# A change to a kernel

A Trainium2 kernel in raw Bass. Each change is traced through the code before it is run; then its result is given, and at the end why.

## The inputs

From the reference program:

~~~python
D_MODEL = 1024
BATCH = 1
SEQ = 128
DEPTH = 1
DEC_BATCH = 1
DEC_SEQ = 512
PAST_LEN = 128
GRID_W = 64
POS_BASE = 10000.0
N_DIR = 2
CONV_W = 4
LN_EPS = 1e-5
RMS_EPS = 1e-6
H_A = 4
DK_A = 128
DV_A = 128
QK_A = H_A * DK_A
W_A = H_A * DV_A
QKV_A = 2 * QK_A + W_A
CHUNK_A = 64
W_B = 512
NB_B = 4
BW_B = W_B // NB_B
LRU_C = 8.0
H_C = 4
DK_C = 128
DV_C = 128
QK_C = H_C * DK_C
W_C = H_C * DV_C
CHUNK_C = 64
N_GROUPS = 4
E_PER_GROUP = 8
N_EXPERTS = N_GROUPS * E_PER_GROUP
TOP_K = 2
D_EXPERT = 256
DN_ALPHA = (2 * DEPTH) ** 0.25
DN_BETA = (8 * DEPTH) ** -0.25
IN_SIZES = (QKV_A, W_B, W_A, N_DIR * H_A, N_DIR * H_A, W_B, QK_C, QK_C, W_C, W_C, N_DIR * H_C, N_DIR * H_C, 3 * D_MODEL)
N_IN = sum(IN_SIZES)
kernel_name = 'hybrid_bidir_deltanet_rglru_mlstm_hmoe_step'
~~~

The reference program's inputs, by name, type and shape:

~~~text
x_prompt: float32 [1, 128, 1024]
x_sample: float32 [1, 512, 1024]
state_delta: float32 [1, 1, 2, 4, 128, 128]
state_lru: float32 [1, 1, 2, 512]
state_mlstm_C: float32 [1, 1, 2, 4, 128, 128]
state_mlstm_n: float32 [1, 1, 2, 4, 128]
state_mlstm_m: float32 [1, 1, 2, 4]
c: float32 [1, 1024]
c_ctx: float32 [1024]
w_mod: float32 [1, 1024, 6144]
b_mod: float32 [1, 6144]
w_in: float32 [1, 1024, 8224]
conv_a: float32 [1, 4, 1536]
delta_a_log: float32 [1, 2, 4]
delta_dt_bias: float32 [1, 2, 4]
delta_norm: float32 [1, 128]
conv_b_w: float32 [1, 4, 512]
conv_b_b: float32 [1, 512]
lru_wa: float32 [1, 2, 4, 128, 128]
lru_ba: float32 [1, 2, 512]
lru_wx: float32 [1, 2, 4, 128, 128]
lru_bx: float32 [1, 2, 512]
lru_lambda: float32 [1, 2, 512]
mlstm_bi: float32 [1, 2, 4]
mlstm_bf: float32 [1, 2, 4]
mlstm_norm: float32 [1, 512]
w_pa: float32 [1, 512, 1024]
w_pb: float32 [1, 512, 1024]
w_pc: float32 [1, 512, 1024]
w_out: float32 [1, 1024, 1024]
ln1_g: float32 [1, 1024]
ln1_b: float32 [1, 1024]
ln2_g: float32 [1, 1024]
ln2_b: float32 [1, 1024]
w_rg: float32 [1, 1024, 4]
b_rg: float32 [1, 4]
w_re: float32 [1, 1024, 32]
b_re: float32 [1, 32]
w_e1: float32 [1, 32, 1024, 256]
w_e3: float32 [1, 32, 1024, 256]
w_e2: float32 [1, 32, 256, 1024]
~~~

## The kernel

This version passes the check below. Parts that the changes do not touch are left out, as marked.

~~~python
import math
import concourse.bass as bass
from concourse import mybir
F32 = mybir.dt.float32
I32 = mybir.dt.int32
ALU = mybir.AluOpType
ACT = mybir.ActivationFunctionType
AX = mybir.AxisListType.X
P = 128
D = 1024
KD = D // P
T_CTX, T_LAT = 128, 512
T = T_CTX + T_LAT
# ... lines 14 to 18 left out
NG, EPG = 4, 8
NE = NG * EPG
# ... lines 21 to 25 left out
C_ID, C_TRI, C_ONE, C_NEG, C_SU, C_IOTA, C_COL = 0, 128, 384, 512, 768, 896, 1536
C_TOK1, C_TOKP = C_COL + 8, C_COL + 16
C_SEL = C_COL + 24
N_CONST = C_COL + 32
# ... lines 30 to 36 left out
def tok(tt):
    return slice(tt * P, tt * P + P)
def ctok(tt):
    lo = 0 if tt == 0 else LAT + (tt - 1) * P
    return slice(lo, lo + P)
N_BLOCK = 10
N_MOD = 12
class Steps:
    def __init__(self, nc, name, labels):
        self.sem = nc.alloc_semaphore(name)
# ... lines 47 to 49 left out
    def step(self, *label):
        self.n += 1
        assert self.at[label] == self.n, (label, self.at[label], self.n)
        return self.sem
    def after(self, *label):
        return self.at[label]
# ... lines 56 to 60 left out
    def after(self, *label, turn):
        return (turn + 1) * self.count + self.at[label]
def program(nc, A, O, stop=99):
# ... lines 64 to 73 left out
    bank = [nc.alloc_psum_tensor(f"bank{i}", [P, 512], F32) for i in range(8)]
    def bc(ap, *shape):
        return ap.to_broadcast(list(shape))
    def heads(ap, n=HD):
        return ap.rearrange("p (h i) -> p h i", h=H)
    cst = sb("cst", [P, N_CONST])
# ... lines 80 to 92 left out
    ident = cst[:, C_ID:C_ID + P]
    tri = [cst[:, C_TRI + P * d:C_TRI + P * d + P] for d in range(2)]
    ones = cst[:, C_ONE:C_ONE + P]
    neg = [cst[:, C_NEG + P * d:C_NEG + P * d + P] for d in range(2)]
    col = lambda c: cst[:, c:c + 1]
    ring = sb("ring", [P, RING, 4096])
    landed = [nc.alloc_semaphore(f"block_landed{i}") for i in range(RING)]
    used = nc.alloc_semaphore("mod_half_used")
    stored = nc.alloc_semaphore("stored")
# ... lines 102 to 115 left out
    def mod_columns(pe, out, rows4):
        for j in range(4):
            mm = pe.matmul(out[:, 2 * j:2 * j + 2], rows4[:, P * j:P * j + P], cst[:, C_SEL:C_SEL + 2], start=True, stop=True)
        return mm
    base0 = cursor[0]
    x_sb = sb("x_sb", [P, NT, D])
    pos_r = sb("pos_r", [P, NT - 1, D // 2])
    pos_c = sb("pos_c", [P, D // 2])
# ... lines 124 to 135 left out
    got_cst = nc.alloc_semaphore("got_constants")
    got_lev = nc.alloc_semaphore("got_levels")
    got_x = [nc.alloc_semaphore(f"got_x{i}") for i in range(NT)]
    got_pos = nc.alloc_semaphore("got_pos")
    got_mod = [nc.alloc_semaphore(f"got_mod{i}") for i in range(4)]
    got_ws = nc.alloc_semaphore("got_w_small")
# ... lines 142 to 149 left out
    with nc.Block("ln1", no_gpsimd_drain=True) as block:
        @block.sync
        def _(sp):
            sp.dma_start(cond_in[:], A["cond"]).then_inc(got_cst, 16)
            sp.dma_start(vec[:], A["vecs"]).then_inc(got_cst, 16)
            sp.dma_start(cst[:, 0:P], A["consts"][:, 0:P]).then_inc(got_cst, 16)
            sp.dma_start(cst[:, C_COL:], A["consts"][:, C_COL:]).then_inc(got_cst, 16)
            for t in range(NT):
                sp.dma_start(x_sb[:, t, :], A["xs"][(t - 1) * P:t * P, :] if t else A["xp"]).then_inc(got_x[t], 16)
                if t == 0:
                    sp.dma_start(pos_c[:], A["pos"][0:P, D // 2:]).then_inc(got_pos, 16)
                    sp.dma_start(pos_r[:], A["pos"][:, 0:D // 2].rearrange("(t p) d -> p t d", p=P)).then_inc(got_pos, 16)
# ... lines 162 to 166 left out
            sp.dma_start(cst[:, P:C_COL], A["consts"][:, P:C_COL]).then_inc(got_lev, 16)
# ... lines 168 to 188 left out
        def _(dve):
# ... lines 190 to 194 left out
            for t in range(NT):
                dve.wait_ge(got_x[t], 16)
                if t:
                    if t == 1:
                        dve.wait_ge(got_pos, 32)
                    lo, hi = x_sb[:, t, 0:D // 2], x_sb[:, t, D // 2:]
# ... lines 201 to 213 left out
            for q in range(2):
                dve.wait_ge(ps.sem, ps.after("columns", 2 + q))
                for m in (q, 2 + q):
                    dve.scalar_tensor_tensor(modc[:, 4 * m:4 * m + 4, :], bank[7][:, 8 * m:8 * m + 8].rearrange("p (j c) -> p j c", c=2), 0.5,
                                             bc(vec[:, V_BMOD + 4 * m:V_BMOD + 4 * m + 4].unsqueeze(2), P, 4, 2),
# ... lines 219 to 290 left out
    got_half = nc.alloc_semaphore("got_mod_half")
    got_half2 = nc.alloc_semaphore("got_mod_half2")
    got_lru = nc.alloc_semaphore("got_w_lru")
# ... lines 294 to 339 left out
    with nc.Block("proj1", no_gpsimd_drain=True) as block:
# ... lines 341 to 505 left out
        def _(dve):
# ... lines 507 to 515 left out
            dve.tensor_tensor(spx[:, 0:40].rearrange("p (t s) -> p t s", s=8), smg[:, :, 8:16],
                              bc(row[:, R_DT:R_DT + 8].unsqueeze(1), P, NT, 8), ALU.add).then_inc(v1.step("sm", 1), 1)
            dve.tensor_tensor(spx[:, 40:80].rearrange("p (t s) -> p t s", s=8), smg[:, :, 24:32],
                              bc(row[:, R_BF:R_BF + 8].unsqueeze(1), P, NT, 8), ALU.add).then_inc(v1.step("sm", 2), 1)
            dve.tensor_tensor(smg[:, :, 16:24], smg[:, :, 16:24],
                              bc(row[:, R_BI:R_BI + 8].unsqueeze(1), P, NT, 8), ALU.add).then_inc(v1.step("sm", 3), 1)
# ... lines 522 to 528 left out
            dve.scalar_tensor_tensor(smg[:, :, 8:16], spx[:, 0:40].rearrange("p (t s) -> p t s", s=8), -1.0,
                                     bc(ea[:].unsqueeze(1), P, NT, 8), ALU.mult, ALU.mult).then_inc(v1.step("sm", 7), 1)
# ... lines 531 to 576 left out
            def scan(d, b):
# ... lines 578 to 585 left out
                for i, (lo, hi, init) in enumerate(((0, P, 0.0), (P, T, h0))):
                    sl = slice(lo, hi) if d == 0 else slice(hi - 1, lo - 1 if lo else None, -1)
# ... lines 588 to 599 left out
            def mod_column(m):
                dve.wait_ge(p1.sem, p1.after("columns", m))
                dve.scalar_tensor_tensor(modc[:, 4 * m:4 * m + 4, :], bank[7 if m < 9 else 6][:, 0:8].rearrange("p (m c) -> p m c", c=2), 0.5,
                                         bc(vec[:, V_BMOD + 4 * m:V_BMOD + 4 * m + 4].unsqueeze(2), P, 4, 2),
# ... lines 604 to 669 left out
    rows_sent = nc.alloc_semaphore("decay_rows_sent")
    got_g = [nc.alloc_semaphore(f"got_decay_rows{t}") for t in range(NT)]
    got_r = [nc.alloc_semaphore(f"got_decays_again{d}") for d in range(2)]
    got_s = nc.alloc_semaphore("got_delta_state")
    got_n = nc.alloc_semaphore("got_n_blocks")
    n_sent = nc.alloc_semaphore("n_blocks_sent")
    x_sent = nc.alloc_semaphore("x_blocks_sent")
    got_d = [nc.alloc_semaphore(f"got_inverse{b}") for b in range(2)]
    got_z, got_o = nc.alloc_semaphore("got_z_block"), nc.alloc_semaphore("got_o_block")
# ... lines 679 to 711 left out
    for g in range(NT):
        more = g + 1 < NT
        lp += pair("qk", g) + pair("u", g) + ([("f5", g + 1)] if more else []) + pair("kdu", g) + ([("x5", g + 1)] if more else []) + pair("o", g)
        lp += pair("dT", g + 1) + [("f6", g + 1)] + pair("ks", g + 1) + [("x6", g + 1)] if more else []
        la += pair("egb", g) + pair("qdec", g) + pair("u", g) + ([("f5", g + 1)] + pair("vb", g + 1) + pair("kd", g + 1)
                                                                 + pair("dT", g + 1) + [("f6", g + 1)] if more else [])
        lv += pair("B", g) + pair("qd", g) + pair("qkm", g) + sil("a", g) + pair("s", g) + ([("x5", g + 1)] if more else []) + sil("b", g) + pair("o", g)
        lv += (pair("w", g + 1) + [("x6", g + 1)] if more else []) + sil("c", g)
# ... lines 720 to 736 left out
    with nc.Block("delta", no_gpsimd_drain=True) as block:
        @block.sync
        def _(sp):
# ... lines 740 to 752 left out
            for t in range(NT):
# ... lines 754 to 756 left out
                for r in range(4):
                    b = slice(BS * r, BS * r + BS)
# ... lines 759 to 772 left out
            def load_inverse(g):
# ... lines 774 to 777 left out
                for d in range(2):
                    t = tile_of(g, d)
                    for r in range(4):
                        b = slice(BS * r, BS * r + BS)
                        src = (x_dram if d else xt_dram)[d, t].rearrange("h r i j -> r i h j")[r]
                        sp.dma_start(heads(dt_[g % 2][d][:])[b, :, b], src).then_inc(got_d[g % 2], 16)
                    for r in ((1, 3) if d else (0, 2)):
                        b = slice(BS * r, BS * r + BS)
# ... lines 786 to 808 left out
        def _(pe):
# ... lines 810 to 956 left out
            for g in range(NT):
                more = g + 1 < NT
# ... lines 959 to 971 left out
                if more:
# ... lines 973 to 984 left out
                if more:
# ... lines 986 to 992 left out
                if more:
# ... lines 994 to 1035 left out
        def _(act):
# ... lines 1037 to 1126 left out
            for g in range(NT):
                more = g + 1 < NT
# ... lines 1129 to 1139 left out
                if more:
                    fold("f5", g + 1)
                evac("b", g)
                if more:
                    weigh(g + 1)
                evac("c", g)
                if more:
# ... lines 1147 to 1182 left out
        def _(dve):
# ... lines 1184 to 1236 left out
            for i in range(1, BS - 1):
# ... lines 1238 to 1241 left out
                dve.tensor_tensor(t_, bc(xb[0:NB, :, i + 1:BS, i:i + 1], NB, 2, n, i), bc(xb[0:NB, :, i:i + 1, 0:i], NB, 2, n, i),
# ... lines 1243 to 1287 left out
            for g in range(NT):
                more = g + 1 < NT
# ... lines 1290 to 1316 left out
                if more:
# ... lines 1318 to 1329 left out
                if more:
# ... lines 1331 to 1336 left out
                dve.scalar_tensor_tensor(o_, o_, vec[:, V_DN:V_DN + 1], heads(orms[:, t, :]), ALU.mult, ALU.mult).then_inc(v3.step("on", t), 1)
                dve.wait_ge(v3.sem, v3.after("on", t))
# ... lines 1339 to 1357 left out
    w_out = nc.alloc_sbuf_tensor_at("w_out", [P, KD, D], F32, offset=stage2_keep)
    cursor[0] = max(cursor[0], stage2_keep + KD * D * 4)
# ... lines 1360 to 1376 left out
    rows = nc.alloc_sbuf_tensor_at("rows", [P, 4, 2, D], F32, offset=rows_off)
    mrd = nc.dram_tensor("mod_rows", (64, P), F32, kind="Internal").ap()
    got_c = nc.alloc_semaphore("got_mlstm_state")
    got_ab = [nc.alloc_semaphore(f"got_ab{i}") for i in range(3)]
    got_wc = [nc.alloc_semaphore(f"got_c{i}") for i in range(3)]
    got_wo = nc.alloc_semaphore("got_w_out")
    got_rows = nc.alloc_semaphore("got_mod_rows")
    mod_sent = nc.alloc_semaphore("mod_rows_sent")
# ... lines 1385 to 1398 left out
    p7 = Steps(nc, "merge_ab_tensor", [(x, i) for i in range(AB) for x in ("gate", "proj")])
    a7 = Steps(nc, "merge_ab_scalar", [("sg", i, x) for i in range(AB) for x in ("ctx", "lat")])
    v7 = Steps(nc, "merge_ab_vector", [x for i in range(AB) for x in [("ctx", i), ("lat", i)] + ([("sum", i)] if i % 2 else [])])
    p8c = Steps(nc, "merge_c_tensor", [("gate", 0)] + [x for j in range(KD) for x in ([("gate", j + 1)] if j + 1 < KD else []) + [("proj", j)]])
# ... lines 1403 to 1416 left out
    with nc.Block("mlstm", no_gpsimd_drain=True) as block:
# ... lines 1418 to 1467 left out
        def _(pe):
            def hd(t, h):
                return t[:, P * h:P * h + P]
            def gate(i):
# ... lines 1472 to 1480 left out
                mm.then_inc(p7.step("gate", i), 1)
# ... lines 1482 to 1497 left out
            for g in range(NT):
                for d in range(2):
# ... lines 1500 to 1503 left out
                    for h in range(H):
                        mm = pe.matmul(hd(qb(d), h), bc(aa[:, d, tile_of(g, d), h:h + 1], P, P), ident, start=True, stop=True)
# ... lines 1506 to 1515 left out
                gate(2 * g)
# ... lines 1517 to 1541 left out
                gate(2 * g + 1)
# ... lines 1543 to 1560 left out
            for i in range(LOOP, AB):
                gate(i)
# ... lines 1563 to 1569 left out
            def gate_c(j):
# ... lines 1571 to 1582 left out
                mm.then_inc(p8c.step("gate", j), 1)
# ... lines 1584 to 1599 left out
        def _(act):
            def squash(i):
                act.wait_ge(p7.sem, p7.after("gate", i))
# ... lines 1603 to 1606 left out
            for g in range(NT):
# ... lines 1608 to 1619 left out
                for d in range(2):
# ... lines 1621 to 1623 left out
                    for h in range(H):
                        hs = slice(P * h, P * h + P)
# ... lines 1626 to 1632 left out
            for j in range(KD):
                s_ = j % 2
                act.wait_ge(p8c.sem, p8c.after("gate", j))
# ... lines 1636 to 1642 left out
        def _(dve):
# ... lines 1644 to 1674 left out
            for g in range(NT):
                for d in range(2):
                    dve.wait_ge(p5.sem, p5.after("arow", g, d))
                    dve.tensor_reduce(s4(d, X_AMAX), heads(qb(d)[:, :]), AX, ALU.max).then_inc(v5.step("amax", g, d), 1)
                for d in range(2):
                    if g:
                        dve.wait_ge(p5.sem, p5.after("pt", g - 1, d))
                    dve.tensor_tensor(heads(am_[d][:]), heads(qb(d)[:, :]), bc(neg[d].unsqueeze(1), P, H, P),
                                      ALU.add).then_inc(v5.step("am", g, d), 1)
                for d in range(2):
                    dve.wait_ge(v5.sem, v5.after("am", g, d))
                    dve.tensor_reduce(s4(d, X_MLOC), heads(am_[d][:]), AX, ALU.max).then_inc(v5.step("mloc", g, d), 1)
# ... lines 1687 to 1704 left out
                for d in range(2):
                    dve.tensor_tensor(heads(am_[d][:]), heads(am_[d][:]), bc(s4(d, X_M).unsqueeze(2), P, H, P),
# ... lines 1707 to 1711 left out
                for d in range(2):
                    dve.wait_ge(v5.sem, v5.after("pm", g, d))
                    dve.tensor_reduce(s4(d, X_DEN), heads(am_[d][:]), AX, ALU.add).then_inc(v5.step("dsum", g, d), 1)
                product(2 * g)
                for d in range(2):
                    dve.wait_ge(p5.sem, p5.after("qc", g, d))
                    dve.wait_ge(a5.sem, a5.after("e", g, d))
                    dve.tensor_tensor(t1_[d][:, 0:3, 0:HD + 1], wide(d)[:, :, 0:HD + 1], bc(sm[d][:, E_WINT:E_WINT + 3].unsqueeze(2), P, 3, HD + 1), ALU.mult)
# ... lines 1720 to 1723 left out
                for d in range(2):
                    dve.tensor_tensor(c_[d][:, :, 0:HD + 1], c_[d][:, :, 0:HD + 1], bc(s4(d, E_SINT).unsqueeze(2), P, H, HD + 1),
# ... lines 1726 to 1752 left out
                for d in range(2):
# ... lines 1754 to 1757 left out
                    dve.tensor_tensor(value if again else heads(h_f[:, t, :]), value, bc(s4(d, X_DEN).unsqueeze(2), P, H, HD), ALU.mult).then_inc(v5.step("h", g, d), 1)
# ... lines 1759 to 1815 left out
    x1 = nc.alloc_sbuf_tensor_at("x1", [P, NT, D], F32, offset=yA_off)
    cursor[0] = stage5_keep
    pos2_r = sb("pos2_r", [P, NT - 1, D // 2])
    pos2_c = sb("pos2_c", [P, D // 2])
    lnr = sb("lnr", [P, 2, D])
    h2 = nc.alloc_sbuf_tensor_at("h2", [P, 3, D], F32, offset=base0 + 8 * CW * 4)
# ... lines 1822 to 1824 left out
    w_r = sb("w_r", [P, KD, NG + NE])
    h2d = nc.dram_tensor("h2_rows", (T, D), F32, kind="Internal").ap()
    yd = nc.dram_tensor("expert_rows", (2 * T, D), F32, kind="Internal").ap()
    got8 = nc.alloc_semaphore("got_ln_rows")
    got_x2 = nc.alloc_semaphore("got_x_again")
    sent8 = [nc.alloc_semaphore(f"h2_sent{i}") for i in range(3)]
    HS = 64
    W13, W2 = KD * 2 * DE, 2 * D
    mT1_off = stage1_keep + NT * H * HD * 4
    h2_end, low_off, smg_off = base0 + 8 * CW * 4 + 3 * D * 4, lev_off, hT_off - NT * 32 * 4
# ... lines 1835 to 1840 left out
    got_w1 = [[nc.alloc_semaphore(f"got_w1_{i}_{x}") for x in range(6)] for i in range(2)]
    got_w2 = [nc.alloc_semaphore(f"got_w2_{x}") for x in range(6)]
# ... lines 1843 to 1849 left out
    def filler(pe, n):
        for _ in range(n):
            pe.matmul(bank[7][:, 0:P], ident, ident, start=True, stop=True)
# ... lines 1853 to 1859 left out
    with nc.Block("out", no_gpsimd_drain=True) as block:
        @block.sync
        def _(sp):
            sp.dma_start(x1[:, 0, :], A["xp"]).then_inc(got_x2, 16)
            sp.dma_start(x1[:, 1:NT, :], A["xs"].rearrange("(t p) d -> p t d", p=P)).then_inc(got_x2, 16)
            sp.dma_start(pos2_c[:], A["pos"][0:P, D // 2:]).then_inc(got_x2, 16)
            sp.dma_start(pos2_r[:], A["pos"][:, 0:D // 2].rearrange("(t p) d -> p t d", p=P)).then_inc(got_x2, 16)
            sp.dma_start(lnr[:], A["ln"][0:2 * D].partition_broadcast(P).rearrange("p (a d) -> p a d", a=2)).then_inc(got8, 16)
# ... lines 1868 to 1880 left out
        def _(pe):
# ... lines 1882 to 1889 left out
            def logits(t):
                for k in range(KD):
                    if k % 4 == 0:
                        pe.wait_ge(a8.sem, a8.after(f"h{k // 4}", t))
                    mm = pe.matmul(bank[6][:, 64 * t:64 * t + NG + NE], hT[:, k, tok(t)], w_r[:, k, :], start=(k == 0), stop=(k == KD - 1))
# ... lines 1895 to 1904 left out
            for i in range(NT + 3):
# ... lines 1906 to 1909 left out
                if i == NT + 1:
                    filler(pe, 10)
# ... lines 1912 to 1915 left out
                if i == NT + 1:
                    filler(pe, 3)
# ... lines 1918 to 1932 left out
        def _(pool):
            pool.wait_ge(got_x2, 64)
            for t in range(1, NT):
                lo, hi = x1[:, t, 0:D // 2], x1[:, t, D // 2:]
# ... lines 1937 to 1939 left out
        def _(dve):
            half = lambda f: slice(512 * f, 512 * f + 512)
# ... lines 1942 to 1994 left out
    NSTAT, NXH = 6, 2 * T // HS
    NSORT = NE - NSTAT
# ... lines 1997 to 2000 left out
    NP = QS * Q_EXTRA // P
    NX = NXH // 2
    NU = NP + NX
    NJ = T // HS
    U_SORT = NSTAT // 2
    cursor[0] = route_base
    lgt = sb("lgt", [P, NT, NG + NE])
# ... lines 2008 to 2013 left out
    mk = sb("mk", [P, 2, NT, NE])
    mall = sb("mall", [P, NT, NE])
# ... lines 2016 to 2020 left out
    least = sb("least", [P, 2, NT, NU + 1])
    mku = sb("mku", [P, 2, NT, NU])
    rhs_off = cursor[0]
    rhs = sb("rhs", [P, 2, NT, 3, NU])
# ... lines 2025 to 2027 left out
    tmp = sb("tmp", [P, 2, NT, NE])
    tmp2 = nc.alloc_sbuf_tensor_at("tmp2", [P, NE, NJ], F32, offset=low_off + 5120)
    more = nc.alloc_sbuf_tensor_at("more", [P, 3, NE], F32, offset=low_off + 7456 + 8 * NU)
    vtmp = nc.alloc_sbuf_tensor_at("vtmp", [P, 3, 2 * NT, NE], F32, offset=tmp_off)
    whose = sb("whose", [P, NXH, NE])
    tab = nc.alloc_sbuf_tensor_at("tab", [P, 2, NU], F32, offset=low_off + 7456)
    lgt_off = route_base
    vals = nc.alloc_sbuf_tensor_at("vals", [P, 3, NE], F32, offset=lgt_off)
    srt = nc.alloc_sbuf_tensor_at("srt", [P, 8, NSORT], F32, offset=lgt_off + 384)
    assert cursor[0] <= route_base + 15008
    cursor[0] = low_off + 8192
    idx = sb("idx", [P, 2, NU], I32)
    gate = sb("gate", [P, NU])
    extra = sb("extra", [P, 1 + NXH], I32)
    order = sb("order", [P, NSORT], I32)
    ig = sb("ig", [P, 6, 1], I32)
    isc = sb("isc", [P, 6, 1], I32)
    gsc = sb("gsc", [P, 6, 1])
    assert cursor[0] <= hT_off
    xg = [nc.alloc_sbuf_tensor_at(f"xg{i}", [P, D], F32, offset=o) for i, o in enumerate((hT_off + 8192, ring_off + 6144))]
    zeroed = nc.alloc_semaphore("gather_zeroed")
    gathered = [nc.alloc_semaphore(f"gathered{i}") for i in range(2)]
    last_row = []
    TOP = [(0, [0]), (1, [0, 1]), (2, [1])]
    SOLO = [(3 + i, [R_TOP + i]) for i in range(R_SOLO - R_TOP)]
    PAIR = [(9 + i, [R_SOLO + 2 * i + h for h in range(2)]) for i in range(3)]
    QUAD = [(12 + i, [R_PAIR + 4 * i + h for h in range(4)]) for i in range(3)]
    TURNS = ([SOLO[0], QUAD[0], SOLO[1], SOLO[2], QUAD[1]] + TOP + [PAIR[0], SOLO[3], SOLO[4], PAIR[1], SOLO[5], QUAD[2], PAIR[2]])
    RANKS = []
    for _, ranks in TURNS:
        RANKS += [r for r in ranks if r not in RANKS]
    def unit_at(n):
        if n < U_SORT:
            return QS * Q_STAT // P + n
        return TURNS[n - U_SORT][0] if n < NP else n
    def loads_of(n):
        if n < U_SORT:
            return [2 * n, 2 * n + 1]
        if n < NP:
            return [NSTAT + RANKS.index(r) for r in TURNS[n - U_SORT][1]]
        return [NE + 2 * (n - NP) + h for h in range(2)]
    def user_of(load):
        return [n for n in range(NU) if load in loads_of(n)][-1]
    def new_loads(n):
        return [x for x in loads_of(n) if x not in loads_of(n - 1)]
    G_MAX, G_MIN, G_SUM, G_P, T_M1, T_M2, T_N1, T_N2, T_E, T_S, W_1, W_2, _ = range(13)
    lv9 = ["lgt", "gmax", "geq", "gv", "gmin", "goh", "lsel0", "lsel1", "m1", "eq1", "v1", "mn1", "oh1", "le2",
           "m2", "eq2", "v2", "mn2", "oh2", "ohs", "mall", "mk1", "mk2", "gsub", "dm", "gsum", "gp", "s", "r", "w1", "w2"]
# ... lines 2076 to 2082 stand in the diff
        @block.sync
        def _(sp):
            for h in range(2):
                load_second(sp, A["experts"][2 + h], 2 + h)
            for h in range(2):
                load_first(sp, A["experts"][4 + h], 4 + h)
            load_second(sp, A["experts"][4], 4)
            sp.wait_ge(v9.sem, v9.after("order"))
            load_second(sp, A["experts"][5], 5)
        @block.scalar
        def _(act):
            act.wait_ge(v9.sem, v9.after("gsub"))
            act.activation(w8[:, 0, :, 0:NG], w8[:, 0, :, 0:NG], ACT.Exp).then_inc(a9.step("gexp"), 1)
            act.wait_ge(v9.sem, v9.after("dm"))
            act.activation(w1s[:, T_E, :], w1s[:, T_E, :], ACT.Exp).then_inc(a9.step("dexp"), 1)
        @block.gpsimd
        def _(pool):
            last_row.extend([pool.to_reg(T - 1), pool.to_reg(2 * T - 1)])
            for x in range(2):
                pool.memset(xg[x][:], 0.0).then_inc(zeroed, 1)
            pool.wait_ge(zeroed, 2)
            for x in range(3):
                pool.wait_ge(sent8[x], 16 * len(range(x, NT, 3)))
            pool.wait_ge(v9.sem, v9.after("idx"))
            for x in range(2):
                pool.indirect_dma_start(xg[x][:], None, h2d, bass.IndirectOffsetOnAxis(idx[:, 0, unit_at(x):unit_at(x) + 1], 0),
# ... lines 2109 to 2115 stand in the diff
            for j in range(1, NT + 1):
                mm = pe.matmul(bank[0][:, NE * j:NE * NT + NE], ones, mall[:, 0:NT + 1 - j, :].rearrange("p t e -> p (t e)"),
                               start=False, stop=(j == NT), skip_group_check=True)
            mm.then_inc(p9.step("rank"), 1)
            filler(pe, 48)
            pe.wait_ge(v9.sem, v9.after("rhs2"))
            for n in range(2 * NT):
                pe.wait_ge(v9.sem, v9.after("oneh", n))
                mm = pe.matmul(bank[1][:, 0:3 * NU], oneh[:, n, :], rhs[:, n % 2, n // 2, :, :].rearrange("p a e -> p (a e)"),
                               start=(n == 0), stop=(n == 2 * NT - 1))
            mm.then_inc(p9.step("tab"), 1)
            filler(pe, 24)
        @block.vector
        def _(dve):
            s1 = lambda x: w1s[:, x, :]
            b_ = lambda ap, n: bc(ap.unsqueeze(2), P, NT, n)
            iota = lambda n: bc(cst[:, C_IOTA:C_IOTA + n].unsqueeze(1), P, NT, n)
            flat = lambda ap: ap.rearrange("p k t -> p (k t)")
            def done(name):
                dve.wait_ge(v9.sem, v9.after(name))
            dve.tensor_tensor(lgt[:], bank[6][:, 0:64 * NT].rearrange("p (t x) -> p t x", x=64)[:, :, 0:NG + NE],
                                  bc(row[:, R_BRG:R_BRG + NG + NE].unsqueeze(1), P, NT, NG + NE), ALU.add).then_inc(v9.step("lgt"), 1)
            done("lgt")
            lg, le = lgt[:, :, 0:NG], lgt[:, :, NG:].rearrange("p t (g e) -> p t g e", g=NG)
            def first_max(x, n, best, low, work, out, names):
                dve.tensor_reduce(s1(best), x, AX, ALU.max).then_inc(v9.step(names[0]), 1)
                done(names[0])
                dve.tensor_tensor(work, x, b_(s1(best), n), ALU.is_equal).then_inc(v9.step(names[1]), 1)
                done(names[1])
                dve.scalar_tensor_tensor(work, work, -64.0, iota(n), ALU.mult, ALU.add).then_inc(v9.step(names[2]), 1)
                done(names[2])
                dve.tensor_reduce(s1(low), work, AX, ALU.min).then_inc(v9.step(names[3]), 1)
                done(names[3])
                dve.tensor_tensor(out, work, b_(s1(low), n), ALU.is_equal).then_inc(v9.step(names[4]), 1)
                done(names[4])
            first_max(lg, NG, G_MAX, G_MIN, w8[:, 1, :, 0:NG], ohg[:], ("gmax", "geq", "gv", "gmin", "goh"))
            group = bc(ohg[:].unsqueeze(3), P, NT, NG, EPG)
            dve.tensor_tensor(lw[:], le, group, ALU.mult).then_inc(v9.step("lsel0"), 1)
            done("lsel0")
            dve.tensor_reduce(w8[:, 2, :, :], lw[:].rearrange("p t g e -> p t e g"), AX, ALU.add).then_inc(v9.step("lsel1"), 1)
            done("lsel1")
# ... lines 2157 to 2163 left out
            dve.tensor_tensor(by_group(mall[:]), group, bc(ohs[:].unsqueeze(2), P, NT, NG, EPG), ALU.mult).then_inc(v9.step("mall"), 1)
            for k in range(2):
                dve.tensor_tensor(by_group(mk[:, k, :, :]), group, bc(ohk[:, k, :, :].unsqueeze(2), P, NT, NG, EPG),
# ... lines 2167 to 2170 left out
            dve.tensor_reduce(s1(G_SUM), w8[:, 0, :, 0:NG], AX, ALU.add).then_inc(v9.step("gsum"), 1)
# ... lines 2172 to 2181 left out
            dve.tensor_scalar(vals[:, 0, 0:NSTAT], cst[:, C_IOTA:C_IOTA + NSTAT], 2.0, float(Q_STAT), ALU.mult, ALU.add).then_inc(v9.step("stat0"), 1)
            dve.memset(vals[:, 2, 0:NSTAT], float(HS // QS)).then_inc(v9.step("stat1"), 1)
            dve.wait_ge(p9.sem, p9.after("rank"))
            rank = bank[0][:, 0:NE * NT].rearrange("p (t e) -> p t e", e=NE)
            count = bank[0][:, NE * NT:NE * NT + NE]
            dve.tensor_tensor(tmp[:], mk[:], bc(rank.unsqueeze(1), P, 2, NT, NE), ALU.mult).then_inc(v9.step("rank"), 1)
            done("rank")
            dve.tensor_reduce(rk[:], tmp[:], AX, ALU.add).then_inc(v9.step("rank1"), 1)
            done("rank1")
            key, pos, few, wide, both_, room, twos = (srt[:, x, :] for x in range(7))
            some = slice(NSTAT, NE)
            dve.scalar_tensor_tensor(key, bank[0][:, NE * NT + NSTAT:NE * NT + NE], float(NE), cst[:, C_IOTA + NSTAT:C_IOTA + NE],
                                     ALU.mult, ALU.subtract).then_inc(v9.step("key"), 1)
            done("key")
            dve.tensor_tensor(ordm[:], bc(key.unsqueeze(1), P, NSORT, NSORT), bc(key.unsqueeze(2), P, NSORT, NSORT),
                              ALU.is_gt).then_inc(v9.step("ahead"), 1)
            done("ahead")
            dve.tensor_reduce(pos, ordm[:], AX, ALU.add).then_inc(v9.step("pos"), 1)
            done("pos")
            dve.tensor_scalar(few, pos, 2.0, 4.0, ALU.mult, ALU.min).then_inc(v9.step("top"), 1)
            dve.tensor_scalar(twos, pos, float(R_TOP), None, ALU.is_lt).then_inc(v9.step("two"), 1)
# ... lines 2203 to 2205 left out
            dve.scalar_tensor_tensor(room, pos, float(R_SOLO), twos, ALU.is_lt, ALU.add).then_inc(v9.step("room0"), 1)
            done("six")
            dve.scalar_tensor_tensor(both_, wide, 20.0, pos, ALU.min, ALU.add).then_inc(v9.step("four"), 1)
            dve.tensor_scalar(few, pos, float(R_PAIR), 1.0, ALU.is_lt, ALU.add).then_inc(v9.step("room1"), 1)
# ... lines 2210 to 2214 left out
            dve.scalar_tensor_tensor(more[:, 2, :], vals[:, 2, :], -float(QS), count, ALU.mult, ALU.add).then_inc(v9.step("left"), 1)
            done("left")
            dve.scalar_tensor_tensor(tmp2[:], bc(cst[:, C_IOTA:C_IOTA + NJ].unsqueeze(1), P, NE, NJ), float(HS), bc(more[:, 2, :].unsqueeze(2), P, NE, NJ),
                                     ALU.mult, ALU.is_lt).then_inc(v9.step("more0"), 1)
            done("more0")
            dve.tensor_reduce(more[:, 0, :], tmp2[:], AX, ALU.add).then_inc(v9.step("more"), 1)
            done("more")
            dve.tensor_tensor_scan(more[:, 1, :], ones[:, 0:NE], more[:, 0, :], 0.0, ALU.mult, ALU.add).then_inc(v9.step("upto"), 1)
            done("upto")
            dve.tensor_tensor(more[:, 2, :], more[:, 1, :], more[:, 0, :], ALU.subtract).then_inc(v9.step("before"), 1)
            done("before")
            dve.scalar_tensor_tensor(more[:, 2, :], more[:, 2, :], float(HS // QS), vals[:, 2, :], ALU.mult, ALU.subtract).then_inc(v9.step("behind"), 1)
            done("behind")
            dve.scalar_tensor_tensor(vals[:, 1, :], more[:, 2, :], float(Q_EXTRA), vals[:, 0, :], ALU.add, ALU.subtract).then_inc(v9.step("jump"), 1)
            done("jump")
            dve.tensor_tensor(vtmp[:], bc(mk[:].rearrange("p k t e -> p (k t) e").unsqueeze(1), P, 3, 2 * NT, NE),
                              bc(vals[:].unsqueeze(2), P, 3, 2 * NT, NE), ALU.mult).then_inc(v9.step("off"), 1)
            done("off")
            dve.tensor_reduce(hj[:], vtmp[:], AX, ALU.add).then_inc(v9.step("off1"), 1)
            done("off1")
            dve.scalar_tensor_tensor(flat(beyond[:]), hj[:, 2, :], float(QS), flat(rk[:]), ALU.mult, ALU.is_le).then_inc(v9.step("q"), 1)
            done("q")
            dve.tensor_tensor(flat(beyond[:]), flat(beyond[:]), hj[:, 1, :], ALU.mult).then_inc(v9.step("w"), 1)
            done("w")
            dve.tensor_tensor(flat(slot[:]), flat(beyond[:]), hj[:, 0, :], ALU.add).then_inc(v9.step("u"), 1)
            done("u")
            dve.scalar_tensor_tensor(slot[:], slot[:], float(QS), rk[:], ALU.mult, ALU.add).then_inc(v9.step("slot"), 1)
            done("slot")
            pairs = lambda ap: ap.rearrange("p k t e -> p (k t) e")
            dve.scalar_tensor_tensor(pairs(least[:]), bc(cst[:, C_IOTA:C_IOTA + NU + 1].unsqueeze(1), P, 2 * NT, NU + 1), float(P),
                                     bc(flat(slot[:]).unsqueeze(2), P, 2 * NT, NU + 1), ALU.mult, ALU.is_le).then_inc(v9.step("least"), 1)
            done("least")
            dve.tensor_reduce(flat(place[:]), pairs(least[:])[:, :, 1:NU + 1], AX, ALU.add).then_inc(v9.step("unit"), 1)
            done("unit")
            dve.scalar_tensor_tensor(place[:], place[:], -float(P), slot[:], ALU.mult, ALU.add).then_inc(v9.step("place"), 1)
            dve.tensor_tensor(mku[:], least[:, :, :, 0:NU], least[:, :, :, 1:NU + 1], ALU.subtract).then_inc(v9.step("mku"), 1)
            done("mku")
            first = cst[:, C_TOK1:C_TOK1 + NT].unsqueeze(1)
            both = cst[:, C_TOK1:C_TOK1 + 16].rearrange("p (k t) -> p k t", k=2)[:, :, 0:NT]
            dve.tensor_tensor(rhs[:, :, :, 0, :], mku[:], bc(first.unsqueeze(3), P, 2, NT, NU), ALU.mult).then_inc(v9.step("rhs0"), 1)
            dve.tensor_tensor(rhs[:, :, :, 1, :], mku[:], bc(both.unsqueeze(3), P, 2, NT, NU), ALU.mult).then_inc(v9.step("rhs1"), 1)
            dve.scalar_tensor_tensor(rhs[:, :, :, 2, :], mku[:], 0.5, bc(w1s[:, W_1:W_1 + 2, :].unsqueeze(3), P, 2, NT, NU), ALU.mult,
                                     ALU.mult).then_inc(v9.step("rhs2"), 1)
# ... lines 2258 to 2263 stand in the diff
            dve.tensor_reduce(tmp2[:, 0:NXH, 0], whose[:], AX, ALU.add).then_inc(v9.step("whose1"), 1)
# ... lines 2265 to 2276 stand in the diff
            dve.tensor_tensor(ordm[:], ordm[:], bc(cst[:, C_IOTA + NSTAT:C_IOTA + NE].unsqueeze(1), P, NSORT, NSORT),
                              ALU.mult).then_inc(v9.step("ord1"), 1)
            done("ord1")
            dve.tensor_reduce(key, ordm[:], AX, ALU.add).then_inc(v9.step("ord2"), 1)
            done("ord2")
            dve.tensor_scalar(order[:], key, 1.0, None, ALU.mult).then_inc(v9.step("order"), 1)
    if stop <= 9:
        return dict(locals())
    xgT = nc.alloc_sbuf_tensor_at("xgT", [P, 2, KD, P], F32, offset=route_base)
    yo = [nc.alloc_sbuf_tensor_at(f"yo{i}", [P, D], F32, offset=o) for i, o in enumerate((route_base + 8192, rows_off + 40960))]
    uh = nc.alloc_sbuf_tensor_at("uh", [P, 2, DE], F32, offset=ring_off + 18432)
    hidT = nc.alloc_sbuf_tensor_at("hidT", [P, 2, 2 * P], F32, offset=route_base + 12288)
    scattered = [nc.alloc_semaphore(f"scattered{i}") for i in range(2)]
    EXPERT = lambda n: A["experts"][bass.ds(n, 1)].rearrange("a p n -> (a p) n")
    class Marks:
        def __init__(self, name, labels):
            self.sem = {x: nc.alloc_semaphore(f"{name}_{x}") for x in labels}
    pt_m = Marks("te", ("xT", "hT", "f1a", "f1", "f2"))
    ac_m = Marks("se", ("x", "tanh", "h", "y"))
    ve_m = Marks("ve", ("x", "u", "hid", "y"))
    po_m = Marks("pe", ("small", "rows"))
    on = lambda units, n: units > 2 * (n - NP)
    in2 = lambda n: 16 * (n // 2 + 1)
    def sync_units(sp):
        def first_half(expert, x, i):
            sp.wait_ge(pt_m.sem[("f1a", "f1")[i]], user_of(x - 6) + 1)
            load_half(sp, EXPERT(expert), x % 6, i)
        def first_halves(expert, x):
            for i in range(2):
                first_half(expert, x, i)
        def expert_of(x):
            r = RANKS[x - NSTAT]
            return sp.value_load(order[0:1, r:r + 1], min_val=0, max_val=NE - 1)
        def second(expert, x):
            sp.wait_ge(pt_m.sem["f2"], user_of(x - 6) + 1)
            load_second(sp, EXPERT(expert), x % 6)
        def sorted_loads(load, n):
            for x in new_loads(n):
                if x > NSTAT + 1 or load is second:
                    load(expert_of(x), x)
        def extra_loads(load, n):
            u = 2 * (n - NP)
            for h, x in enumerate(loads_of(n)):
                with sp.If(units > u + h):
                    load(sp.value_load(extra[0:1, 1 + u + h:2 + u + h], min_val=0, max_val=NE - 1), x)
        for i in range(2):
            for x in (NSTAT, NSTAT + 1):
                first_half(expert_of(x), x, i)
        for n in range(U_SORT, NP):
            sorted_loads(first_halves, n)
            if n > U_SORT:
                sorted_loads(second, n - 1)
        units = sp.value_load(extra[0:1, 0:1], min_val=0, max_val=NXH)
        extra_loads(first_halves, NP)
        sorted_loads(second, NP - 1)
        def rest(n):
            with sp.If(on(units, n)):
                if n + 1 < NU:
                    extra_loads(first_halves, n + 1)
                extra_loads(second, n)
                if n + 1 < NU:
# ... lines 2338 to 2340 left out
    def pool_units(pool):
        def prepare(n):
# ... lines 2343 to 2346 left out
            if n >= 2:
                pool.tensor_copy(ig[:, n % 6, :], idx[:, 0, unit_at(n):unit_at(n) + 1])
            pool.tensor_copy(gsc[:, n % 6, :], gate[:, unit_at(n):unit_at(n) + 1]).then_inc(po_m.sem["small"], 1)
# ... lines 2350 to 2353 left out
        def scatter(n):
            if n >= 2:
                pool.wait_ge(scattered[n % 2], in2(n - 2))
            pool.tensor_copy(isc[:, n % 6, :], idx[:, 1, unit_at(n):unit_at(n) + 1]).then_inc(po_m.sem["rows"], 1)
# ... lines 2358 to 2360 left out
            pool.indirect_dma_start(yd, bass.IndirectOffsetOnAxis(isc[:, n % 6, :], 0), yo[n % 2][:], None,
# ... lines 2362 to 2367 left out
        units = pool.value_load(extra[0:1, 0:1], min_val=0, max_val=NXH)
# ... lines 2369 to 2375 left out
        def rest(n):
            with pool.If(on(units, n)):
                if n + 4 < NU:
# ... lines 2379 to 2383 left out
                if n + 1 < NU:
# ... lines 2385 to 2387 left out
    def pe_units(pe):
# ... lines 2389 to 2403 left out
        def ready(got, each, n, h):
            x = loads_of(n)[h]
            pe.wait_ge(got[x % 6], each * (x // 6 + 1))
# ... lines 2407 to 2411 left out
        def parts(n):
            w = P // len(loads_of(n))
            return [(slice(w * h, w * h + w), x % 6) for h, x in enumerate(loads_of(n))]
# ... lines 2415 to 2429 left out
        def ffn2(n, halves=4):
# ... lines 2431 to 2436 left out
            for f in range(2):
                for k in range(2):
                    for hs, w in parts(n):
                        at = D * k + 512 * f
# ... lines 2441 to 2451 left out
        units = pe.value_load(extra[0:1, 0:1], min_val=0, max_val=NXH)
        def xT_if(n):
            if n < NU:
# ... lines 2455 to 2457 left out
        def ffn1_if(n):
            if n < NU:
# ... lines 2460 to 2473 left out
        def rest(n):
            with pe.If(on(units, n)):
# ... lines 2476 to 2482 left out
                if n + 1 < NU:
# ... lines 2484 to 2486 left out
    def act_units(act):
# ... lines 2488 to 2515 left out
        units = act.value_load(extra[0:1, 0:1], min_val=0, max_val=NXH)
        def x_if(n):
            if n < NU:
# ... lines 2519 to 2521 left out
        def tanh_if(n):
            if n < NU:
# ... lines 2524 to 2534 left out
        def rest(n):
            with act.If(on(units, n)):
# ... lines 2537 to 2540 left out
                if n + 1 < NU:
# ... lines 2542 to 2544 left out
    def dve_units(dve):
# ... lines 2546 to 2557 left out
        def y_(n):
# ... lines 2559 to 2561 left out
            dve.tensor_copy(yo[n % 2][:, 512:D], bank[6][:, :]).then_inc(ve_m.sem["y"], 1)
# ... lines 2563 to 2569 left out
        units = dve.value_load(extra[0:1, 0:1], min_val=0, max_val=NXH)
        def x_if(n):
            if n < NU:
                with dve.If(on(units, n)):
                    x_(n)
                    dve.nop()
        def hid_if(n):
            if n < NU:
                with dve.If(on(units, n)):
                    hid_(n)
                    dve.nop()
        hid_(NP - 1)
        x_if(NP)
        y_(NP - 2)
        hid_if(NP)
        x_if(NP + 1)
        y_(NP - 1)
        def rest(n):
            with dve.If(on(units, n)):
                hid_if(n + 1)
                x_if(n + 2)
                y_(n)
                if n + 1 < NU:
                    rest(n + 1)
                dve.nop()
        rest(NP)
    with nc.Block("experts", no_gpsimd_drain=True) as block:
        @block.sync
        def _(sp):
            sync_units(sp)
        @block.gpsimd
        def _(pool):
            pool_units(pool)
        @block.tensor
        def _(pe):
            pe_units(pe)
        @block.scalar
        def _(act):
            act_units(act)
        @block.vector
        def _(dve):
            dve_units(dve)
    if stop <= 10:
        return dict(locals())
    cursor[0] = rows_off + 2 * D * 4
    yt = sb("yt", [P, NT, 2, D])
# ... lines 2616 to 2621 stand in the diff
    got_l2 = nc.alloc_semaphore("got_ln2_rows")
    v11 = Steps(nc, "final_vector", turns8(NT + 1, (0, ("g0", "g1", "res", "mv")), (1, ("rec", "gain", "out"))))
    a11 = Steps(nc, "final_scalar", [(x, t) for t in range(NT) for x in ("square", "sqrt")])
    p11 = Steps(nc, "final_tensor", [("sum", t) for t in range(NT)])
    with nc.Block("final", no_gpsimd_drain=True) as block:
# ... lines 2627 to 2633 stand in the diff
                sp.wait_ge(v11.sem, v11.after("out", t))
                sp.dma_start(O["y"][t * P:t * P + P, :], x1[:, t, :]).then_inc(out_sent, 16)
# ... lines 2636 to 2646 stand in the diff
        @block.scalar
        def _(act):
            for t in range(NT):
                act.wait_ge(v11.sem, v11.after("mv", t))
                act.activation(yt[:, t, 1, :], x1[:, t, :], ACT.Square, bias=mv11[:, t, 0:1], accum_out=mv11[:, t, 1:2]).then_inc(
                    a11.step("square", t), 1)
                act.wait_ge(a11.sem, a11.after("square", t))
                act.activation(rs11[:, t:t + 1], mv11[:, t, 1:2], ACT.Sqrt, bias=col(E_LN), scale=1.0 / D).then_inc(a11.step("sqrt", t), 1)
        @block.vector
        def _(dve):
            def residual(t):
                dve.wait_ge(p11.sem, p11.after("sum", t))
                for f in range(2):
                    fs = slice(512 * f, 512 * f + 512)
                    dve.tensor_tensor(yt[:, t, 0, fs], bank[2 * (t % 4) + f][:, :], rows[:, 0, 1 if t else 0, fs],
                                      ALU.mult).then_inc(v11.step(f"g{f}", t), 1)
                dve.wait_ge(v11.sem, v11.after("g1", t))
                dve.scalar_tensor_tensor(x1[:, t, :], x1[:, t, :], ALPHA, yt[:, t, 0, :], ALU.mult, ALU.add,
                                         accum_out=st11[:, t:t + 1]).then_inc(v11.step("res", t), 1)
                dve.wait_ge(v11.sem, v11.after("res", t))
                dve.tensor_scalar(mv11[:, t, 0:1], st11[:, t:t + 1], -1.0 / D, None, ALU.mult).then_inc(v11.step("mv", t), 1)
            def norm(t):
                dve.wait_ge(a11.sem, a11.after("sqrt", t))
                dve.reciprocal(rs11[:, t:t + 1], rs11[:, t:t + 1]).then_inc(v11.step("rec", t), 1)
                dve.scalar_tensor_tensor(x1[:, t, :], x1[:, t, :], mv11[:, t, 0:1], lnr2[:, 0, :], ALU.add,
                                         ALU.mult).then_inc(v11.step("gain", t), 1)
                dve.wait_ge(v11.sem, v11.after("gain", t))
                dve.scalar_tensor_tensor(x1[:, t, :], x1[:, t, :], rs11[:, t:t + 1], lnr2[:, 1, :], ALU.mult,
                                         ALU.add).then_inc(v11.step("out", t), 1)
            for i in range(NT + 1):
                if i < NT:
                    residual(i)
                if i == 1:
                    dve.wait_ge(got_l2, 16)
                if i:
                    norm(i - 1)
    return dict(locals())
def host_layout(i):
    import numpy as np
    f = {k: np.asarray(v) for k, v in i.items()}
    out = {}
# ... lines 2688 to 2711 left out
    for b, name in enumerate(("w_pa", "w_pb", "w_pc")):
        gate = w_in[:, 5152 + D * b:5152 + D * (b + 1)].reshape(KD, P, KD, P)
        merge[:, :, b, 0:KD] = gate.transpose(2, 1, 0, 3)
        merge[:, :, b, KD:] = f[name][0].reshape(4, P, KD, P).transpose(2, 1, 0, 3)
    out["merge"] = merge.reshape(KD, P, -1)
    out["w_out"] = np.ascontiguousarray(f["w_out"][0].reshape(KD, P, D).transpose(1, 0, 2))
    out["w_r"] = np.ascontiguousarray(np.concatenate([f["w_rg"][0], f["w_re"][0]], axis=1).reshape(KD, P, NG + NE).transpose(1, 0, 2))
    out["ln"] = np.concatenate([f[n].reshape(-1) for n in ("ln1_g", "ln1_b", "ln2_g", "ln2_b")])
    experts = np.empty((NE, P, KD * 2 * DE + 2 * D), w_in.dtype)
    first = experts[:, :, :KD * 2 * DE].reshape(NE, P, KD, 2, DE)
    for b, name in enumerate(("w_e1", "w_e3")):
        first[:, :, :, b] = f[name][0].reshape(NE, KD, P, DE).transpose(0, 2, 1, 3)
    experts[:, :, KD * 2 * DE:].reshape(NE, P, 2, D)[:] = f["w_e2"][0].reshape(NE, 2, P, D).transpose(0, 2, 1, 3)
# ... lines 2725 to 2727 left out
def shape_constants():
# ... lines 2729 to 2738 left out
    c[:, C_IOTA:C_IOTA + NT * P] = np.arange(NT * P)
# ... lines 2740 to 2744 left out
    freqs = np.exp(-math.log(10000.0) * np.arange(D // 4, dtype=np.float32) / (D // 4)).astype(np.float32)
# ... lines 2746 to 2749 left out
OUTPUTS = {"lru": (P, 8), "delta": (2, P, H * HD), "mc": (2, P, H * HD), "mn": (2, P, H), "mm": (8,), "y": (T, D)}
# ... lines 2751 to 2768 left out
~~~

## The check

Each version is built for the chip and then run in the instruction-level simulator with its race detector on. The run must end, and the outputs must be finite and agree with the reference within bounds. A version can fail by a data race, a semaphore race, a deadlock, NaN or inf, wrong values, a read of memory that it has not written, or a refusal by the build. The simulator fills memory that was never written with NaN and refuses most reads of bytes that still belong to an earlier tile.

## Change 1, to the kernel above

~~~diff
--- before.py
+++ after.py
@@ -2076,7 +2076,7 @@
     lv9 += ["stat0", "stat1", "rank", "rank1", "key", "ahead", "pos", "top", "two", "six", "room0", "four", "room1", "base", "room", "left",
             "more0", "more", "upto", "before", "behind", "jump", "off", "off1", "q", "w", "u", "slot"]
     lv9 += ["least", "unit", "place", "mku", "rhs0", "rhs1", "rhs2"] + [("oneh", n) for n in range(2 * NT)]
-    lv9 += ["whose", "whose1", "extra", "n_extra", "tab", "idx", "gate", "ord0", "ord1", "ord2", "order"]
+    lv9 += ["tab", "idx", "gate", "whose", "whose1", "extra", "n_extra", "ord0", "ord1", "ord2", "order"]
     v9 = Steps(nc, "route_vector", [x if isinstance(x, tuple) else (x,) for x in lv9])
     a9, p9 = Steps(nc, "route_scalar", [("gexp",), ("dexp",)]), Steps(nc, "route_tensor", [("rank",), ("tab",)])
     with nc.Block("route", no_gpsimd_drain=True) as block:
@@ -2109,7 +2109,7 @@
                                         bounds_check=last_row[0], oob_is_err=False).then_inc(gathered[x], 16)
         @block.tensor
         def _(pe):
-            filler(pe, 22)
+            filler(pe, 14)
             pe.wait_ge(v9.sem, v9.after("mall"))
             pe.matmul(bank[0][:, 0:NE * NT], cst[:, C_SU:C_SU + P], mall[:].rearrange("p t e -> p (t e)"),
                       start=True, stop=False, skip_group_check=True)
@@ -2258,6 +2258,12 @@
             for n in range(2 * NT):
                 dve.tensor_scalar(oneh[:, n, :], cst[:, C_IOTA:C_IOTA + P], place[:, n % 2, n // 2:n // 2 + 1], None,
                                   ALU.is_equal).then_inc(v9.step("oneh", n), 1)
+            dve.wait_ge(p9.sem, p9.after("tab"))
+            slots = bank[1][:, 0:2 * NU].rearrange("p (a e) -> p a e", a=2)
+            dve.tensor_scalar(tab[:], slots, 1.0, 65536.0, ALU.is_lt, ALU.mult).then_inc(v9.step("tab"), 1)
+            done("tab")
+            dve.scalar_tensor_tensor(idx[:], slots, -1.0, tab[:], ALU.add, ALU.add).then_inc(v9.step("idx"), 1)
+            dve.tensor_scalar(gate[:], bank[1][:, 2 * NU:3 * NU], 1.0, None, ALU.mult).then_inc(v9.step("gate"), 1)
             sums = bc(more[:, 1, :].unsqueeze(1), P, NXH, NE)
             dve.tensor_tensor(whose[:], sums, bc(cst[:, C_IOTA:C_IOTA + NXH].unsqueeze(2), P, NXH, NE), ALU.is_le).then_inc(v9.step("whose"), 1)
             done("whose")
@@ -2265,12 +2271,6 @@
             done("whose1")
             dve.tensor_scalar(extra[:, 1:1 + NXH], tmp2[:, 0:NXH, 0], float(NE - 1), None, ALU.min).then_inc(v9.step("extra"), 1)
             dve.tensor_scalar(extra[:, 0:1], more[:, 1, NE - 1:NE], 1.0, None, ALU.mult).then_inc(v9.step("n_extra"), 1)
-            dve.wait_ge(p9.sem, p9.after("tab"))
-            slots = bank[1][:, 0:2 * NU].rearrange("p (a e) -> p a e", a=2)
-            dve.tensor_scalar(tab[:], slots, 1.0, 65536.0, ALU.is_lt, ALU.mult).then_inc(v9.step("tab"), 1)
-            done("tab")
-            dve.scalar_tensor_tensor(idx[:], slots, -1.0, tab[:], ALU.add, ALU.add).then_inc(v9.step("idx"), 1)
-            dve.tensor_scalar(gate[:], bank[1][:, 2 * NU:3 * NU], 1.0, None, ALU.mult).then_inc(v9.step("gate"), 1)
             dve.tensor_tensor(ordm[:], bc(pos.unsqueeze(1), P, NSORT, NSORT), bc(cst[:, C_IOTA:C_IOTA + NSORT].unsqueeze(2), P, NSORT, NSORT),
                               ALU.is_equal).then_inc(v9.step("ord0"), 1)
             done("ord0")
@@ -2616,6 +2616,7 @@
     st11 = sb("st11", [P, NT])
     mv11 = sb("mv11", [P, NT, 2])
     rs11 = sb("rs11", [P, NT])
+    got_y0 = nc.alloc_semaphore("got_first_columns")
     got_y = [nc.alloc_semaphore(f"got_y{i}") for i in range(NT)]
     out_sent = nc.alloc_semaphore("out_sent")
     lnr2 = nc.alloc_sbuf_tensor_at("lnr2", [P, 2, D], F32, offset=stage2_keep)
@@ -2627,7 +2628,8 @@
         @block.sync
         def _(sp):
             for t in range(NT):
-                sp.dma_start(yt[:, t, :, :], yd.rearrange("(k r) d -> r k d", k=2)[t * P:t * P + P]).then_inc(got_y[t], 16)
+                for cs, got in [(slice(0, 512), got_y0), (slice(512, D), got_y[0])] if t == 0 else [(slice(0, D), got_y[t])]:
+                    sp.dma_start(yt[:, t, :, cs], yd.rearrange("(k r) d -> r k d", k=2)[t * P:t * P + P, :, cs]).then_inc(got, 16)
                 if t == 1:
                     sp.dma_start(lnr2[:], A["ln"][2 * D:4 * D].partition_broadcast(P).rearrange("p (a d) -> p a d", a=2)).then_inc(got_l2, 16)
             for t in range(NT):
@@ -2636,11 +2638,12 @@
             sp.wait_ge(out_sent, 16 * NT)
         @block.tensor
         def _(pe):
+            filler(pe, 30)
             for t in range(NT):
-                pe.wait_ge(got_y[t], 16)
                 if t >= 4:
                     pe.wait_ge(v11.sem, v11.after("g1", t - 4))
                 for f in range(2):
+                    pe.wait_ge(got_y0 if t == 0 and f == 0 else got_y[t], 16)
                     for k in range(2):
                         mm = pe.matmul(bank[2 * (t % 4) + f][:, :], ident, yt[:, t, k, 512 * f:512 * f + 512], start=(k == 0), stop=(k == 1))
                 mm.then_inc(p11.step("sum", t), 1)
~~~

### Trace

1. Hunks in order.
   - `lv9` moves `tab, idx, gate` ahead of `whose, whose1, extra, n_extra`.
   - In the route block, `filler(pe, 22)` becomes `filler(pe, 14)` (bank 7).
   - The DVE group that waits on `p9` "tab" and writes `tab`, `idx`, `gate` moves in front of the `whose` group.
   - A new semaphore `got_y0` is added.
   - The final-block load of tile 0 is split by columns over `got_y0` and `got_y[0]`.
   - PE in the final block gains `filler(pe, 30)`, and its data wait moves into the `f` loop.

2. Do labels and issue order agree? `step` asserts `self.at[label] == self.n`. The new issue order is the ten `oneh` (n = 0..9), then tab, idx, gate, whose, whose1, extra, n_extra, ord0, ord1, ord2, order. The new list has the same eleven names after `oneh`, in that order, none twice. The assert holds, and "order" keeps its number.

3. Does the moved group overwrite something that `whose` still needs? `tab` starts at `low_off + 7456` and holds 2·NU fp32, 8·NU bytes. `more` starts at `low_off + 7456 + 8 * NU`, exactly behind it. `whose` reads `more[:, 1, :]`, `n_extra` reads `more[:, 1, NE-1:NE]`, so both still find their sums. `tmp2` covers 32·10·4 = 1280 bytes from 5120, ending at 6400, below `tab`. `idx` and `gate` start at `low_off + 8192` in their own `sb` ranges, and `extra` follows them.

4. Are the same-engine dependences closed? `tab` reads bank 1 after `dve.wait_ge(p9.sem, p9.after("tab"))`, and `idx` reads `tab` after `done("tab")`. `whose1` reads `whose` after `done("whose")`, and `extra` reads `tmp2` after the wait on whose1. The last writer of `more[:, 1, :]` is "upto", waited for by `done("upto")`. `gate` has no reader on DVE; the waits on whose and on ord0 cover it by count. Every new neighbour pair has disjoint outputs.

5. Can the earlier wait on PE deadlock? PE needs "rhs2" and each `oneh`, all issued before DVE waits for "tab". Nothing PE waits for comes from `whose` or `extra`. No cycle.

6. Who relied on idx implying that `extra` was finished? Pool waits `v9.after("idx")` and then gathers through `idx` into `xg`. Those `xg` bytes were already zeroed by Pool's memsets with no `v9` wait, so a new conflict with `whose` or `tmp2` cannot come from the gather alone. `load_second(sp, ..., 5)` waits for "order", still last. `extra` is first read in the experts block, after the route block has ended.

7. The reduced filler only removes writes to `bank[7][:, 0:P]`, which nothing here reads. The first real matmul is still behind the wait on "mall".

8. Split load, t = 0: the first DMA moves columns 0..511 of both k and adds 16 to `got_y0`; the second moves 512..1023 and adds 16 to `got_y[0]`. For t = 1..4 one DMA moves 0..1023 on `got_y[t]`. Source `[128, 2, 512]` matches `yt[:, 0, :, cs]`, with contiguous 2 KiB rows. The Trainium skill's DMA page warns that two DMAs in flight sharing a semaphore can pass a wait early; here each has its own, waited at the full 16.

9. PE reads. t = 0, f = 0 uses columns 0..511 after `got_y0`; f = 1 uses 512..1023 after `got_y[0]`. t = 2 waits `got_y[2]` before f = 0 and harmlessly again. t = 4 waits `g1` of tile 0, then `got_y[4]`, and reuses banks 0 and 1. "sum" rides on the last f = 1 matmul; the skill's TensorE page states that matmuls complete in program order, so DVE's overwrite of `yt[:, 0, 0, fs]` follows both loads and all reads.

10. Does the new filler collide on bank 7? Within the final block, bank 7 is written at t = 3, f = 1, with `start=True`, on the same in-order engine; DVE reads it only after sum(3). Could a reader from the experts block still be in it? Many lines of that block are left out. However, `lgt` reads bank 6 in the route block with no wait for PE's logits: block ends act as the ordering point between PE and DVE here. The filler comes after such an end. `ident` stays live, since the real sums use it.

11. Does one more semaphore exceed the supply? The printed allocations amount to roughly half of the 256 on the core, of which some are reserved; no tile space changes.

12. No fault was found. The riskiest new access is the filler's write to bank 7 at the start of the final block, closed by the experts block's end. Next is the f = 0 read of the split tile, closed by `pe.wait_ge(got_y0 if t == 0 and f == 0 else got_y[t], 16)`. The forecast is a pass.

Verdict before the run: it passes the check (chance of passing: 93 in 100).

### Result

The version passed the check. It also gave the right result on a Trainium2 chip.

## Why change 1 passed

A near version failed with a data race:

~~~text
RaceCondition: Single-core race (core 0)
WRITE(ew2_5_5935) without proper synchronization with prior op READ(more_6445) which is DVE instruction #1164, but this WRITE is only synchronized with DVE instructions through #1163. The current op is SDMA packets on HWDGE queue of SP (qSPDynamicHW) engines 0,1,2,3,4,5,6,7,8,9,10,11,12,13,14,15 (#226 on engine 0).
Prior Instruction I-6752 : DVE TensorTensor out=[dt.float32@whose_6447_set:[[640, 128], [1, 640]]] in=[dt.float32@more_6445_set+32:[[96, 128], [0, 20], [1, 32]], dt.float32@cst_49_set+896:[[1568, 128], [1, 20], [0, 32]]] op=AluOpType.is_le  update:S[route_vector]++1
[cut]
~~~

From that version to this one:

~~~diff
--- before.py
+++ after.py
@@ -2077,5 +2077,5 @@
             "more0", "more", "upto", "before", "behind", "jump", "off", "off1", "q", "w", "u", "slot"]
     lv9 += ["least", "unit", "place", "mku", "rhs0", "rhs1", "rhs2"] + [("oneh", n) for n in range(2 * NT)]
-    lv9 += ["tab", "idx", "gate", "ord0", "ord1", "ord2", "order", "whose", "whose1", "extra", "n_extra"]
+    lv9 += ["tab", "idx", "gate", "whose", "whose1", "extra", "n_extra", "ord0", "ord1", "ord2", "order"]
     v9 = Steps(nc, "route_vector", [x if isinstance(x, tuple) else (x,) for x in lv9])
     a9, p9 = Steps(nc, "route_scalar", [("gexp",), ("dexp",)]), Steps(nc, "route_tensor", [("rank",), ("tab",)])
@@ -2265,4 +2265,11 @@
             dve.scalar_tensor_tensor(idx[:], slots, -1.0, tab[:], ALU.add, ALU.add).then_inc(v9.step("idx"), 1)
             dve.tensor_scalar(gate[:], bank[1][:, 2 * NU:3 * NU], 1.0, None, ALU.mult).then_inc(v9.step("gate"), 1)
+            sums = bc(more[:, 1, :].unsqueeze(1), P, NXH, NE)
+            dve.tensor_tensor(whose[:], sums, bc(cst[:, C_IOTA:C_IOTA + NXH].unsqueeze(2), P, NXH, NE), ALU.is_le).then_inc(v9.step("whose"), 1)
+            done("whose")
+            dve.tensor_reduce(tmp2[:, 0:NXH, 0], whose[:], AX, ALU.add).then_inc(v9.step("whose1"), 1)
+            done("whose1")
+            dve.tensor_scalar(extra[:, 1:1 + NXH], tmp2[:, 0:NXH, 0], float(NE - 1), None, ALU.min).then_inc(v9.step("extra"), 1)
+            dve.tensor_scalar(extra[:, 0:1], more[:, 1, NE - 1:NE], 1.0, None, ALU.mult).then_inc(v9.step("n_extra"), 1)
             dve.tensor_tensor(ordm[:], bc(pos.unsqueeze(1), P, NSORT, NSORT), bc(cst[:, C_IOTA:C_IOTA + NSORT].unsqueeze(2), P, NSORT, NSORT),
                               ALU.is_equal).then_inc(v9.step("ord0"), 1)
@@ -2274,11 +2281,4 @@
             done("ord2")
             dve.tensor_scalar(order[:], key, 1.0, None, ALU.mult).then_inc(v9.step("order"), 1)
-            sums = bc(more[:, 1, :].unsqueeze(1), P, NXH, NE)
-            dve.tensor_tensor(whose[:], sums, bc(cst[:, C_IOTA:C_IOTA + NXH].unsqueeze(2), P, NXH, NE), ALU.is_le).then_inc(v9.step("whose"), 1)
-            done("whose")
-            dve.tensor_reduce(tmp2[:, 0:NXH, 0], whose[:], AX, ALU.add).then_inc(v9.step("whose1"), 1)
-            done("whose1")
-            dve.tensor_scalar(extra[:, 1:1 + NXH], tmp2[:, 0:NXH, 0], float(NE - 1), None, ALU.min).then_inc(v9.step("extra"), 1)
-            dve.tensor_scalar(extra[:, 0:1], more[:, 1, NE - 1:NE], 1.0, None, ALU.mult).then_inc(v9.step("n_extra"), 1)
     if stop <= 9:
         return dict(locals())
~~~

The easiest place to break is the reuse of `more` by expert weights. SP executes `sp.wait_ge(v9.sem, v9.after("order"))` and then `load_second(sp, A["experts"][5], 5)`. In the passing version `whose` and `n_extra`, which read `more[:, 1, :]`, are issued before `order`. Each DVE step adds one to `v9.sem`, so the value for `order` cannot be reached until both have added theirs.

The near version put the `whose` group after `order`, in the code and in `lv9`. Its message names the pair: WRITE(ew2_5_5935), on SP's hardware queue, against READ(more_6445) by DVE instruction #1164, a TensorTensor with `is_le`, which is `whose`. The write was synchronized only through #1163, likely `order`, the instruction issued just before. The label list moved consistently there, so the builder's assert could not catch it.

The message shows that the load covers bytes of `more`; the offset of that weight buffer is not printed. The deciding rule comes from the code and the message: a wait covers only the steps counted up to its value. The split load of `yt` is guarded separately by `got_y0` and `got_y[0]`, each waited at 16.

The trace in hindsight. The forecast was right. Step 6 holds the deciding fact, `load_second(sp, ..., 5)` waits for "order", "still last", but only in passing: it does not say that this load overwrites `more`. Step 3 tested overlaps among the route buffers only, and step 12 ranked the bank 7 filler as riskiest, not this access. Step 11 counts only the printed allocations; since many lines are left out, that count alone does not show that the limit holds. Step 10 rested partly on left-out experts code and on inferring that block ends order PE and DVE. The simulator pass settles the label order, bank 7 and the semaphore supply for the checker; the separate chip run gave the right result.

To carry over. When a group of reads moves within a counted semaphore sequence, find each other engine's wait that guards reuse of the bytes read, here SP's wait on `order` before a weight load, and check that every such read is still counted before it.
